# A change to a kernel

A Trainium2 kernel in raw Bass. Each change is traced through the code before it is run; then its result is given, and at the end why.

## The inputs

From the reference program:

~~~python
D_MODEL = 1024
BATCH = 1
SEQ = 1024
DEPTH = 1
CHUNK = 64
N_MIXERS = 2
N_FOX = (DEPTH + N_MIXERS - 1) // N_MIXERS
N_S5 = DEPTH // N_MIXERS
FOX_HEADS = 16
FOX_HEAD_DIM = 64
FOX_WIDTH = FOX_HEADS * FOX_HEAD_DIM
Q_BLOCK = 128
FORGET_BIAS_INIT = 2.0
S5_WIDTH = D_MODEL
S5_GROUP = 16
S5_GROUPS = S5_WIDTH // S5_GROUP
S5_STATE = 64
DT_MIN = 1e-3
DT_MAX = 1e-1
PLE_DIM = 256
RMS_EPS = 1e-6
NEG_INF = -1e30
kernel_name = "fox_s5_interleaved_sandwich_ple"
~~~

The reference program's inputs, by name, type and shape:

~~~text
x: float32 [1, 1024, 1024]
p: float32 [1, 1, 1024, 256]
ln_pre: float32 [1, 1024]
ln_post: float32 [1, 1024]
fox_w_in: float32 [1, 1024, 4112]
fox_b_f: float32 [1, 16]
fox_w_out: float32 [1, 1024, 1024]
s5_w_in: float32 [0, 1024, 2048]
s5_lambda_re: float32 [0, 64, 64]
s5_lambda_im: float32 [0, 64, 64]
s5_log_dt: float32 [0, 64]
s5_b_re: float32 [0, 64, 64, 16]
s5_b_im: float32 [0, 64, 64, 16]
s5_c_re: float32 [0, 64, 16, 64]
s5_c_im: float32 [0, 64, 16, 64]
s5_d: float32 [0, 1024]
s5_w_glu: float32 [0, 1024, 1024]
s5_b_glu: float32 [0, 1024]
s5_w_out: float32 [0, 1024, 1024]
ple_w_proj: float32 [1, 256, 1024]
ple_w_gate: float32 [1, 1024, 1024]
ple_b_gate: float32 [1, 1024]
~~~

## The kernel

This version passes the check below. Parts that the changes do not touch are left out, as marked.

~~~python
from contextlib import ExitStack
import numpy as np
import concourse.bass as bass
from concourse import mybir
from concourse.alu_op_type import AluOpType as ALU
F32 = mybir.dt.float32
F32R = mybir.dt.float32r
BF16 = mybir.dt.bfloat16
ACT = mybir.ActivationFunctionType
P = 128
D = 1024
T = 1024
KT = D // P
TT = T // P
HEADS = 16
HD = 64
PAIRS = HEADS // 2
QUADS = HEADS // 4
VC = 4 * HD + 4
PLE = 256
PK = PLE // P
EPS = 1e-6
NEG = -1e30
BIG = 3e38
HALF = 512
GW = 256
GROUPS = T // GW
UNITS = 2 * GROUPS
SCALE = HD ** -0.5
MMS = 3
W_HALF = (0, 1, 0)
M_HALF = (0, 0, 1)
BLOCK = KT * MMS
QK_BLOCKS = 4
U_Z = 2 * PAIRS
U_Y = U_Z + KT
U_G = U_Y + KT
U_END = U_G + KT
CHUNKS = [(g, r, c) for g in range(GROUPS) for r in range(2) for c in range(g + 1)]
NCH = len(CHUNKS)
LAG = CHUNKS.index((GROUPS - 1, 0, 0))
def chunks_until(g, r):
    return CHUNKS.index((g, r, g)) + 1
FILL = (8, 8, 18, 18, 14, 14, 8, 8)
FILL_TO = [sum(FILL[:j + 1]) for j in range(TT)]
def step_order(first=False, last=False):
    def chunks_of(j):
        g = GROUPS - 1 if j < 2 else (j - 2) // 2
        back = int(j < 2)
        return [] if first and back else [(back, n) for n, (a, r, _) in enumerate(CHUNKS) if (a, r) == (g, j % 2)]
    order, filled = [], 0
    def fill(until):
        nonlocal filled
        while filled < until and not last:
            m1 = min(until, (filled // BLOCK + 1) * BLOCK)
            order.append(("fill", filled, m1))
            filled = m1
            if filled % BLOCK == 0:
                order.append(("block", filled // BLOCK - 1))
    if first:
        fill(BLOCK)
    for j in range(TT):
        mine = chunks_of(j)
        following = chunks_of(j + 1) if j + 1 < TT else [(0, LAG)]
        order.append(("logits", j))
        start = filled
        for q, chunk in enumerate(mine):
            ahead = mine[q + 1] if q + 1 < len(mine) else following[0] if j % 2 == 0 else None
            if ahead:
                order.append(("turn", *ahead))
            if q == 0:
                order.append(("exp", j))
            fill(start + (FILL_TO[j] - start) * (q + 1) // len(mine))
            order.append(("weigh", *chunk))
        if not mine:
            order.append(("exp", j))
            fill(FILL_TO[j])
        order.append(("scale", j))
        if j % 2 and following:
            order.append(("turn", *following[0]))
    return order
TAIL = [x for n in range(LAG, NCH) for x in
        ([("turn", 0, n + 1)] if n + 1 < NCH else []) +
        [("fill", (n - LAG) * 2 * BLOCK // (NCH - LAG), (n + 1 - LAG) * 2 * BLOCK // (NCH - LAG)), ("weigh", 0, n)]]
def key_width(j):
    w = (j + 1) * P
    return w, (1 if w <= HALF else 2)
PLACES = 4
PLACE_W = [(TT - PLACES + 1 + s) * P for s in range(PLACES)]
PLACE_AT = [sum(PLACE_W[:s]) for s in range(PLACES)]
HEAD_W = sum(PLACE_W)
def build(nc, x_nat, x_t, wv, w_all, w_ple, p_t, f_bias, g_pre, g_post, b_gate, scratch, out_t):
    with ExitStack() as ctx:
        def sb(name, shape, dt):
            return ctx.enter_context(nc.sbuf_tensor(name, shape, dt))
        def sem(name):
            return ctx.enter_context(nc.semaphore(name))
        xh = sb("xh", [P, KT, T], F32R)
        xl = sb("xl", [P, KT, T], F32R)
        qk = sb("qk", [P, 2, 4, T], F32R)
        vs = sb("vs", [P, TT, 2, P], F32R)
        pt = sb("pt", [P, 2, 2, 2, GW], F32R)
        wraw = sb("wraw", [P, KT * P], F32)
        wsp = sb("wsp", [P, 2, 2, KT * P], F32R)
        vo = sb("vo", [P, PAIRS, T], F32)
# ... lines 106 to 120 left out
        oc = sb("oc", [P, 2, GW], F32)
        ps = ctx.enter_context(nc.psum_tensor("ps", [P, 8, HALF], F32))
        SB, TB, OB, PB = 0, 4, 6, 7
# ... lines 124 to 136 left out
        def f32(ap):
            return ap.bitcast(F32)
        def banks(bank, n=2):
            return ps[:, bank:bank + n, :].rearrange("p b n -> p (b n)")
        def lp_at(r, j):
            at = r * HEAD_W + PLACE_AT[j % PLACES]
            return lp[:, at:at + (j + 1) * P]
# ... lines 144 to 147 left out
        ple_in = [sem(f"ple_in{i}") for i in range(2)]
        out_done = [sem(f"out_done{i}") for i in range(2)]
        p_in = [sem(f"p_in{i}") for i in range(PK)]
        (vecs_in, w_in, cb_in, gates_out) = map(sem, ("vecs_in", "w_in", "cb_in", "gates_out"))
        (zeros_set, const_set, x_hi, x_lo, wv_hi, wv_lo, wv_used, v_ready, v_used_act, v_used_dve) = map(sem, (
            "zeros_set", "const_set", "x_hi", "x_lo", "wv_hi", "wv_lo", "wv_used", "v_ready", "v_used_act", "v_used_dve"))
        (squares, col_act, col_dve, diag_set, rstd_spread, rstd_set, fl_turned, gate_act, gate_dve) = map(sem, (
            "squares", "col_act", "col_dve", "diag_set", "rstd_spread", "rstd_set", "fl_turned", "gate_act", "gate_dve"))
        (w_hi, w_lo, block_ready, block_scaled, block_hi, block_lo) = map(sem, (
            "w_hi", "w_lo", "block_ready", "block_scaled", "block_hi", "block_lo"))
        (logits_ready, logits_set, probs_set, sums_inverted, probs_scaled) = map(sem, (
            "logits_ready", "logits_set", "probs_set", "sums_inverted", "probs_scaled"))
        (turned, pt_hi, pt_lo, pv_done, o_copied, o_added, vs_hi, vs_lo) = map(sem, (
            "turned", "pt_hi", "pt_lo", "pv_done", "o_copied", "o_added", "vs_hi", "vs_lo"))
        (chunk_ready, z_scaled, z_sig, z_mul, oz_set, oz_hi, oz_lo, p_hi, p_lo) = map(sem, (
            "chunk_ready", "z_scaled", "z_sig", "z_mul", "oz_set", "oz_hi", "oz_lo", "p_hi", "p_lo"))
        (y_set, sq_set, sq_added, sum_ready, x1_scaled, x1_set, x1_hi, x1_lo) = map(sem, (
            "y_set", "sq_set", "sq_added", "sum_ready", "x1_scaled", "x1_set", "x1_hi", "x1_lo"))
        (ple_hi, ple_lo, ple_ready, g_sig, g_mul, g_add, sq_clear) = map(sem, (
            "ple_hi", "ple_lo", "ple_ready", "g_sig", "g_mul", "g_add", "sq_clear"))
        act_passed, dve_passed = sem("act_passed"), sem("dve_passed")
        block = ctx.enter_context(nc.Block())
        def later(c):
            return not (isinstance(c, int) and c < 2)
        def wait_apart(eng, passed):
            eng.sem_inc(passed, 1)
        @block.sync
        def _(sp):
            def load_w(u, first=False):
                if not first:
                    sp.wait_ge(w_lo, u)
                sp.dma_start(wraw[:], w_all[bass.ds(u, 1), :, :].rearrange("o p n -> p (o n)")).then_inc(w_in, 16)
            def load_gates(pr):
                for r in range(2):
                    sp.dma_start(cb[:, r, :], scratch[bass.ds(pr * 2 + r, 1), :].to_broadcast([P, T])).then_inc(cb_in, 16)
            for i, v in enumerate((g_pre, g_post, b_gate)):
                sp.dma_start(vecs[:, i, :], v).then_inc(vecs_in, 16)
            sp.dma_start(bf[:], f_bias).then_inc(vecs_in, 16)
            sp.dma_start(vo[:, 0, :], x_t[0, :, :]).then_inc(x_in[0], 16)
            sp.dma_start(wv_raw[0], wv[0, :, :, :]).then_inc(wv_in[0], 16)
            for k in range(1, KT):
                sp.dma_start(vo[:, k, :], x_t[k, :, :]).then_inc(x_in[k], 16)
            sp.dma_start(wv_raw[1], wv[1, :, :, :]).then_inc(wv_in[1], 16)
            load_w(0, first=True)
# ... lines 192 to 205 left out
            with sp.Fori(0, PAIRS - 1) as pr:
# ... lines 207 to 209 left out
                load_gates(pr + 1)
            sp.wait_ge(logits_set, PAIRS * 2 * TT)
            for k in range(PK):
                sp.dma_start(cb[:, k, :], p_t[k, :, :]).then_inc(p_in[k], 16)
# ... lines 214 to 216 left out
            def load_ple(c, par):
                if later(c):
                    sp.wait_ge(ple_lo, c - 1)
                sp.dma_start(ple_raw[par], w_ple[bass.ds(c, 1), :, :].rearrange("o p n -> p (o n)")).then_inc(ple_in[par], 16)
            load_ple(0, 0)
            load_ple(1, 1)
# ... lines 223 to 226 left out
            def store(c, par):
                sp.wait_ge(g_add, c + 1)
                sp.dma_start(out_t[bass.ds(c, 1), :, :].rearrange("o p n -> p (o n)"), work[par]).then_inc(out_done[par], 16)
            with sp.Fori(0, KT // 2 - 1) as i:
                for h in range(2):
                    load_w(i * 2 + U_G + 2 + h)
                    load_ple(i * 2 + 2 + h, h)
                    store(i * 2 + h, h)
            for c in (KT - 2, KT - 1):
                store(c, c % 2)
            for par in range(2):
                sp.wait_ge(out_done[par], KT // 2 * 16)
        @block.gpsimd
        def _(pool):
            nc.gpsimd.memset(zeros[:], 0.0).then_inc(zeros_set, 1)
            nc.gpsimd.memset(ones[:], 1.0).then_inc(const_set, 1)
            pool.wait_ge(zeros_set, 1)
            nc.gpsimd.affine_select(out=ident[:], in_=zeros[:], compare_op=ALU.not_equal, fill=1.0, base=0,
                                    pattern=[[-1, P]], channel_multiplier=1).then_inc(const_set, 1)
            nc.gpsimd.affine_select(out=mask16[:], in_=zeros[:], compare_op=ALU.is_ge, fill=NEG, base=0,
                                    pattern=[[-1, P]], channel_multiplier=1).then_inc(const_set, 1)
            pool.wait_ge(const_set, 2)
            nc.gpsimd.tensor_copy(ident16[:], ident[:]).then_inc(const_set, 1)
            with pool.Fori(0, PAIRS) as pr:
                for g in range(GROUPS):
                    for r in range(2):
                        head = slice(HD * r, HD * r + HD)
                        if g == 0 and r == 0:
                            pool.wait_ge(vs_lo, (pr + 1) * 2)
                        pool.wait_ge(o_copied, pr * UNITS + 2 * g + r + 1)
                        dst = vo[head, bass.ds(pr, 1), g * GW:(g + 1) * GW].rearrange("p o n -> p (o n)")
                        nc.gpsimd.tensor_tensor(dst, oc[head, 0, :], oc[head, 1, :], ALU.add).then_inc(o_added, 1)
            pool.wait_ge(o_added, PAIRS * UNITS)
            def gate_o(c, par):
                pool.wait_ge(z_mul, c + 1)
                o = vo[:, bass.ds(c, 1), :].rearrange("p o n -> p (o n)")
                nc.gpsimd.tensor_tensor(o, o, work[par], ALU.mult).then_inc(oz_set, 1)
            with pool.Fori(0, KT // 2) as i:
                for h in range(2):
                    gate_o(i * 2 + h, h)
            for c in range(KT):
                pool.wait_ge(x_res_in[c % 2], (c // 2 + 1) * 16)
                pool.wait_ge(x1_scaled, c + 1)
                nc.gpsimd.tensor_tensor(vo[:, c, :], vo[:, c, :], x_res[c % 2], ALU.add).then_inc(x1_set, 1)
        @block.tensor
        def _(pe):
            mm = nc.tensor.matmul
            pe.wait_ge(const_set, 4)
            def v_chunk(c):
                for k in range(KT):
                    pe.wait_ge(x_lo, k + 1)
                    if k % 2 == 0:
                        pe.wait_ge(wv_lo, c * (KT // 2) + k // 2 + 1)
                    for t in range(TT):
                        if k == 0 and not isinstance(c, int):
                            pe.wait_ge((v_used_act, v_used_dve)[t % 2], (c - 1) * (TT // 2) + t // 2 + 1)
                        for n in range(MMS):
                            m = mm(ps[:, t, 0:VC], (xh, xl)[M_HALF[n]][:, k, t * P:(t + 1) * P], wv_sp[:, k, W_HALF[n], :],
                                   start=(k == 0 and n == 0), stop=(k == KT - 1 and n == MMS - 1))
                        if k == KT - 1:
                            m.then_inc(v_ready, 1)
                    if k % 2 and k < KT - 1:
                        m.then_inc(wv_used, 1)
            v_chunk(0)
# ... lines 291 to 294 left out
            def spread_rstd():
                for n in range(2):
                    m = mm(ps[:, 2 + n, :], ones[:], diag[:, 4 * n:4 * n + 4, :].rearrange("p t n -> p (t n)"),
                           start=True, stop=True)
                m.then_inc(rstd_spread, 1)
# ... lines 300 to 304 left out
            def project(par, n, m0, m1, bank):
                for m in range(m0, m1):
                    k, e = divmod(m, MMS)
                    last = mm(ps[:, bank, :], wsp[:, par, W_HALF[e], k * P:(k + 1) * P],
                              (xh, xl)[M_HALF[e]][:, k, n * HALF:(n + 1) * HALF], start=(m == 0), stop=(m == BLOCK - 1))
                return last
            def qk_part(pr, f0, f1):
                b, m0 = divmod(f0, BLOCK)
                if m0 == 0:
                    if b % 2 == 0:
                        pe.wait_ge(w_lo, pr * 2 + b // 2 + 1)
                    if not (isinstance(pr, int) and pr == 0 and b == 0):
                        pe.wait_ge(block_lo, pr * QK_BLOCKS + b)
                last = project(b // 2, b % 2, m0, m0 + f1 - f0, PB)
                if m0 + f1 - f0 == BLOCK:
                    last.then_inc(block_ready, 1)
            for b in range(QK_BLOCKS):
                qk_part(0, b * BLOCK, (b + 1) * BLOCK)
            def logits(pr, par, j, first):
                w, nb = key_width(j)
                part = w // nb
                cols = max(part, 2 * P)
                if j == 0:
                    pe.wait_ge(block_lo, (pr + 1) * QK_BLOCKS)
                if not first:
                    pe.wait_ge(logits_set, pr * 2 * TT + 2 * j)
                for e in range(MMS):
                    for b in range(nb):
                        for r in range(2):
                            head = slice(HD * r, HD * r + HD)
                            mm(ps[:, SB + 2 * r + b, 0:cols], qk[head, par, W_HALF[e], j * P:(j + 1) * P],
                               qk[head, par, 2 + M_HALF[e], b * part:b * part + cols],
                               start=(e == 0), stop=(e == MMS - 1 and b < nb - 1), skip_group_check=True)
                for r in range(2):
                    mm(ps[:, SB + 2 * r + nb - 1, part - P:part], ident16[:], mask16[:], start=False, stop=True,
                       skip_group_check=True).then_inc(logits_ready, 1)
            def turn(pr, n):
                g, r, c = CHUNKS[n]
                if c == 0:
                    pe.wait_ge(probs_scaled, pr * 2 * TT + (2 * g + 1) * 2 + r + 1)
                if not isinstance(pr, int) or pr * NCH + n >= 2:
                    pe.wait_ge(pt_lo, pr * NCH + n - 1)
                for i in range(2):
                    for q in range(2):
                        key, query = 2 * c + i, 2 * g + q
                        src = zeros[:] if key > query else lp_at(r, query)[:, key * P:(key + 1) * P]
                        m = nc.tensor.transpose(ps[:, TB + n % 2, i * GW + q * P:i * GW + (q + 1) * P], src, ident[:])
                m.then_inc(turned, 1)
            def weigh(pr, n):
                g, r, c = CHUNKS[n]
                if c == 0:
                    if g == 0 and r == 0:
                        pe.wait_ge(vs_lo, pr * 2 + 1)
                    if not (isinstance(pr, int) and pr == 0 and g == 0 and r == 0):
                        pe.wait_ge(o_copied, pr * UNITS + 2 * g + r)
                if g == 1 and r == 0 and c == 1:
                    pe.wait_ge(vs_lo, pr * 2 + 2)
                pe.wait_ge(pt_lo, pr * NCH + n + 1)
                for i in range(2):
                    for h in range(2):
                        m = mm(ps[:, OB, 0:GW], vs[:, 2 * c + i, r, :], pt[:, n % 2, h, i, :],
                               start=(c == 0 and i == 0 and h == 0), stop=(c == g and i == 1 and h == 1))
                m.then_inc(pv_done, 1)
            def step(pr, par, first=False, last=False):
                for what, *a in step_order(first, last):
                    if what == "logits":
                        logits(pr, par, a[0], first and a[0] == 0)
                    elif what == "turn":
                        turn(pr - a[0], a[1])
                    elif what == "fill":
                        qk_part(pr + 1, a[0], a[1])
                    elif what == "weigh":
                        weigh(pr - a[0], a[1])
# ... lines 378 to 382 left out
            for what, *a in TAIL:
# ... lines 384 to 387 left out
                else:
                    if a[0] == 0:
                        pe.wait_ge(logits_set, PAIRS * 2 * TT)
                        pe.wait_ge(w_lo, U_Z + 1)
                    n, m0 = divmod(a[0], BLOCK)
                    m = project(0, n, m0, m0 + a[1] - a[0], n)
                    if a[1] == 2 * BLOCK:
                        m.then_inc(chunk_ready, 1)
            def whole(u, par, split=None):
                pe.wait_ge(w_lo, u + 1)
                for n in range(2):
                    for k in range(KT):
                        if split is not None and n == 0:
                            pe.wait_ge(split, k + 1)
                        last = project(par, n, k * MMS, (k + 1) * MMS, 2 * par + n)
                last.then_inc(chunk_ready, 1)
            whole(U_Z + 1, 1)
            with pe.Fori(1, KT // 2) as i:
# ... lines 406 to 419 left out
            def embed(c, par):
                pe.wait_ge(ple_lo, c + 1)
                for n in range(2):
                    for m in range(PK * MMS):
                        k, e = divmod(m, MMS)
                        last = mm(ps[:, 4 + 2 * par + n, :], ple_sp[:, par, W_HALF[e], k * P:(k + 1) * P],
                                  p_sp[:, M_HALF[e], k, n * HALF:(n + 1) * HALF],
                                  start=(m == 0), stop=(m == PK * MMS - 1))
                last.then_inc(ple_ready, 1)
            pe.wait_ge(p_lo, PK)
            embed(0, 0)
# ... lines 431 to 443 left out
        def _(act):
            A = nc.scalar.activation
            act.wait_ge(vecs_in, 4 * 16)
            def wv_split(c, par, kk, c_int):
                if kk == 0:
                    act.wait_ge(wv_in[par], (c_int // 2 + 1) * 16)
                if c_int > 0:
                    if kk < KT // 2 - 1:
                        act.wait_ge(wv_used, (c_int - 1) * (KT // 2 - 1) + kk + 1)
                    else:
                        act.wait_ge(v_ready, c_int * TT)
                A(wv_sp[:, 2 * kk:2 * kk + 2, 0, :], wv_raw[par][:, 2 * kk:2 * kk + 2, :], ACT.Copy).then_inc(wv_hi, 1)
            for k in range(KT):
                act.wait_ge(x_in[k], 16)
                A(xh[:, k, :], vo[:, k, :], ACT.Copy, scale=g_pre_sb[:, k:k + 1]).then_inc(x_hi, 1)
                if k % 2 == 0:
                    wv_split(0, 0, k // 2, 0)
# ... lines 461 to 465 left out
            def root(which):
                act.wait_ge(col_dve, which * 5 + 1)
                A(col[:, 3, :], col[:, 1, :], ACT.Ln).then_inc(col_act, 1)
                act.wait_ge(col_act, which * 2 + 1)
                A(col[:, 2, :], col[:, 3, :], ACT.Exp, scale=-0.5).then_inc(col_act, 1)
            root(0)
            for c in range(QUADS):
# ... lines 473 to 477 left out
                for t in range(0, TT, 2):
                    act.wait_ge(v_ready, c * TT + t + 1)
                    A(vo[:, 2 * c:2 * c + 2, t * P:(t + 1) * P], ps[:, t, 0:2 * P].rearrange("p (a n) -> p a n", a=2),
                      ACT.Copy, scale=col[:, 2, t:t + 1])
                    A(fl[:, t, 4 * c:4 * c + 4], ps[:, t, 2 * P:VC], ACT.Copy, scale=col[:, 2, t:t + 1]).then_inc(v_used_act, 1)
                if c + 1 < QUADS:
                    wv_split(c + 1, (c + 1) % 2, KT // 2 - 1, c + 1)
            def w_split(u, par, before, count):
                act.wait_ge(w_in, (u + 1) * 16)
                if before is not None:
                    act.wait_ge(before, count)
                A(wsp[:, par, 0, :], wraw[:], ACT.Copy).then_inc(w_hi, 1)
            w_split(0, 0, None, 0)
            w_split(1, 1, None, 0)
# ... lines 492 to 495 left out
            def block_split(pr, par, b):
                act.wait_ge(block_scaled, pr * QK_BLOCKS + b + 1)
                A(qk[:, par, 2 * (b // 2), (b % 2) * HALF:(b % 2 + 1) * HALF], ps[:, PB, :], ACT.Copy).then_inc(block_hi, 1)
            for b in range(QK_BLOCKS):
                block_split(0, 0, b)
                if b == 1:
                    w_split(2, 0, block_ready, 2)
            def exp(pr, j):
                for r in range(2):
                    act.wait_ge(logits_set, pr * 2 * TT + 2 * j + r + 1)
                    A(lp_at(r, j), lp_at(r, j), ACT.Exp, scale=-1.0, bias=nmax[:, 2 * j + r:2 * j + r + 1],
                      accum_out=rsum[:, 2 * j + r:2 * j + r + 1]).then_inc(probs_set, 1)
            def turned_hi(pr, n):
                act.wait_ge(turned, pr * NCH + n + 1)
                if not isinstance(pr, int) or pr * NCH + n >= 2:
                    act.wait_ge(pv_done, pr * NCH + n - 1)
                A(pt[:, n % 2, 0, :, :], ps[:, TB + n % 2, :].rearrange("p (i n) -> p i n", i=2), ACT.Copy).then_inc(pt_hi, 1)
            def o_copy(pr, n):
                g, r, c = CHUNKS[n]
                if c < g:
                    return
                unit = pr * UNITS + 2 * g + r
                act.wait_ge(pv_done, pr * NCH + n + 1)
                if not isinstance(pr, int) or unit >= 2:
                    act.wait_ge(o_added, unit - 1)
                head = slice(HD * r, HD * r + HD)
                A(oc[head, 0, :], ps[0:HD, OB, 0:GW], ACT.Copy)
                A(oc[head, 1, :], ps[HD:P, OB, 0:GW], ACT.Copy).then_inc(o_copied, 1)
            def v_split(pr, first):
                if not first:
                    act.wait_ge(pv_done, pr * NCH)
                for t0, t1 in ((0, 2), (2, TT)):
                    src = vo[:, bass.ds(pr, 1), t0 * P:t1 * P].rearrange("p o (s d) -> p (o s) d", d=HD)
                    wait_apart(act, act_passed)
                    A(vs[:, t0:t1, :, 0:HD].rearrange("p t r d -> p (t r) d"), src, ACT.Copy).then_inc(vs_hi, 1)
            def step(pr, par, first=False, last=False):
                for what, *a in step_order(first, last):
                    if what == "logits":
                        if a[0] == 0:
                            w_split(pr * 2 + 3, 1, block_ready, (pr + 1) * QK_BLOCKS)
                        if a[0] == 2:
                            v_split(pr, first)
                        if a[0] == 5 and not last:
                            w_split(pr * 2 + 4, 0, block_ready, (pr + 1) * QK_BLOCKS + 2)
                    elif what == "exp":
                        exp(pr, a[0])
                    elif what == "turn":
                        turned_hi(pr - a[0], a[1])
                    elif what == "block":
                        block_split(pr + 1, 1 - par, a[0])
                    elif what == "weigh":
                        o_copy(pr - a[0], a[1])
# ... lines 548 to 559 left out
            def z_chunk(c, par):
                act.wait_ge(chunk_ready, c + 1)
                w_split(c + U_Z + 2, par, None, 0)
                act.wait_ge(z_scaled, c + 1)
                if later(c):
                    act.wait_ge(oz_set, c - 1)
                A(work[par], banks(2 * par), ACT.Sigmoid).then_inc(z_sig, 1)
            act.wait_ge(o_copied, PAIRS * UNITS)
            z_chunk(0, 0)
            z_chunk(1, 1)
# ... lines 570 to 575 left out
            for k in range(KT):
                act.wait_ge(oz_set, k + 1)
                A(xh[:, k, :], vo[:, k, :], ACT.Copy).then_inc(oz_hi, 1)
            def y_chunk(c, par):
                act.wait_ge(chunk_ready, c + KT + 1)
                y = vo[:, bass.ds(c, 1), :].rearrange("p o n -> p (o n)")
                wait_apart(act, act_passed)
                A(y, banks(2 * par), ACT.Copy).then_inc(y_set, 1)
                w_split(c + U_Y + 2, par, None, 0)
                act.wait_ge(y_set, c + 1)
                if later(c):
                    act.wait_ge(sq_added, c - 1)
                wait_apart(act, act_passed)
                A(work[par], y, ACT.Square).then_inc(sq_set, 1)
            y_chunk(0, 0)
# ... lines 591 to 595 left out
            def ple_split(c, par):
                act.wait_ge(ple_in[par], (c - par + 2) * 8)
                if later(c):
                    act.wait_ge(ple_ready, c - 1)
                A(ple_sp[:, par, 0, :], ple_raw[par], ACT.Copy).then_inc(ple_hi, 1)
            ple_split(0, 0)
            ple_split(1, 1)
            for k in range(KT):
                act.wait_ge(x1_set, k + 1)
                A(xh[:, k, :], vo[:, k, :], ACT.Copy).then_inc(x1_hi, 1)
            def g_chunk(c, par, more=True):
                act.wait_ge(chunk_ready, c + 2 * KT + 1)
                if more:
                    w_split(c + U_G + 2, par, None, 0)
                    ple_split(c + 2, par)
                if later(c):
                    act.wait_ge(out_done[par], (c - par) * 8)
                wait_apart(act, act_passed)
                A(work[par], banks(2 * par), ACT.Sigmoid,
                  bias=b_gate_sb[:, bass.ds(c, 1)]).then_inc(g_sig, 1)
            g_chunk(0, 0)
            g_chunk(1, 1)
# ... lines 618 to 623 left out
        def _(dve):
            tt, ts, stt = nc.vector.tensor_tensor, nc.vector.tensor_scalar, nc.vector.scalar_tensor_tensor
            def lo(out, whole, hi, done):
                tt(out, whole, f32(hi), ALU.subtract).then_inc(done, 1)
            def factors(which, sums, ready, count):
                n = which * 5
                mean, factor, work_ = (col[:, i, :] for i in (1, 2, 3))
                dve.wait_ge(ready, count)
                ts(mean, sums, 1.0 / D, EPS, ALU.mult, ALU.add).then_inc(col_dve, 1)
                dve.wait_ge(col_act, which * 2 + 2)
                tt(work_, factor, factor, ALU.mult).then_inc(col_dve, 1)
                dve.wait_ge(col_dve, n + 2)
                tt(work_, work_, mean, ALU.mult).then_inc(col_dve, 1)
                dve.wait_ge(col_dve, n + 3)
                ts(work_, work_, -0.5, 1.5, ALU.mult, ALU.add).then_inc(col_dve, 1)
                dve.wait_ge(col_dve, n + 4)
                tt(factor, factor, work_, ALU.mult).then_inc(col_dve, 1)
# ... lines 641 to 645 left out
            def wv_lo_part(c, kk):
                dve.wait_ge(wv_hi, c * (KT // 2) + kk + 1)
                k = slice(2 * kk, 2 * kk + 2)
                lo(wv_sp[:, k, 1, :], wv_raw[c % 2][:, k, :], wv_sp[:, k, 0, :], wv_lo)
            for k in range(KT):
                dve.wait_ge(x_hi, k + 1)
                stt(out=xl[:, k, :], in0=vo[:, k, :], scalar=g_pre_sb[:, k:k + 1], in1=f32(xh[:, k, :]),
                    op0=ALU.mult, op1=ALU.subtract).then_inc(x_lo, 1)
                if k % 2 == 0:
                    wv_lo_part(0, k // 2)
            factors(0, col[:, 0, :], squares, TT)
            for c in range(QUADS):
                if c + 1 < QUADS:
                    for kk in range(KT // 2 - 1):
                        wv_lo_part(c + 1, kk)
                for t in range(1, TT, 2):
                    dve.wait_ge(v_ready, c * TT + t + 1)
                    ts(vo[:, 2 * c:2 * c + 2, t * P:(t + 1) * P], ps[:, t, 0:2 * P].rearrange("p (a n) -> p a n", a=2),
                       col[:, 2, t:t + 1], None, ALU.mult)
                    ts(fl[:, t, 4 * c:4 * c + 4], ps[:, t, 2 * P:VC], col[:, 2, t:t + 1], None, ALU.mult).then_inc(v_used_dve, 1)
                if c + 1 < QUADS:
                    wv_lo_part(c + 1, KT // 2 - 1)
            def w_split(u, par):
                dve.wait_ge(w_hi, u + 1)
                lo(wsp[:, par, 1, :], wraw[:], wsp[:, par, 0, :], w_lo)
            w_split(0, 0)
            w0, w1, w2, w3 = gate_work
            dve.wait_ge(fl_turned, 1)
            ts(w1, ps[0:HEADS, 0:2, :].rearrange("p b n -> p (b n)"), bf[:], None, ALU.add).then_inc(gate_dve, 1)
            dve.wait_ge(gate_dve, 1)
            stt(out=w2, in0=w1, scalar=-1.0, in1=w1, op0=ALU.mult, op1=ALU.min).then_inc(gate_dve, 1)
            w_split(1, 1)
            dve.wait_ge(rstd_spread, 1)
            nc.vector.tensor_copy(rstd_b[:], banks(2)).then_inc(rstd_set, 1)
            dve.wait_ge(gate_act, 2)
            stt(out=w2, in0=w1, scalar=0.0, in1=w3, op0=ALU.min, op1=ALU.subtract).then_inc(gate_dve, 1)
            nc.vector.memset(w0, 1.0).then_inc(gate_dve, 1)
            dve.wait_ge(gate_dve, 4)
            nc.vector.tensor_tensor_scan(w1, w0, w2, 0.0, ALU.mult, ALU.add).then_inc(gate_dve, 1)
            dve.wait_ge(gate_dve, 5)
            ts(w0, w1, -1.0 / SCALE, None, ALU.mult).then_inc(gate_dve, 1)
            def block_scale(pr, b):
                dve.wait_ge(block_ready, pr * QK_BLOCKS + b + 1)
                tt(ps[:, PB, :], ps[:, PB, :], rstd_b[:, (b % 2) * HALF:(b % 2 + 1) * HALF], ALU.mult).then_inc(block_scaled, 1)
            def block_rest(pr, par, b):
                dve.wait_ge(block_hi, pr * QK_BLOCKS + b + 1)
                half = slice((b % 2) * HALF, (b % 2 + 1) * HALF)
                lo(qk[:, par, 2 * (b // 2) + 1, half], ps[:, PB, :], qk[:, par, 2 * (b // 2), half], block_lo)
            dve.wait_ge(rstd_set, 1)
            for b in range(QK_BLOCKS):
                block_scale(0, b)
                block_rest(0, 0, b)
                if b == 1:
                    w_split(2, 0)
            def logits(pr, j, first):
                w, nb = key_width(j)
                if j == 0:
                    dve.wait_ge(cb_in, (pr + 1) * 32)
                for r in range(2):
                    if j >= PLACES:
                        dve.wait_ge(turned, pr * NCH + chunks_until((j - PLACES) // 2, r))
                    elif not first:
                        dve.wait_ge(turned, (pr - 1) * NCH + chunks_until((j + PLACES) // 2, r))
                    dve.wait_ge(logits_ready, pr * 2 * TT + 2 * j + r + 1)
                    wait_apart(dve, dve_passed)
                    src = ps[:, SB + 2 * r:SB + 2 * r + nb, 0:w // nb]
                    nc.vector.tensor_tensor_reduce(
                        out=lp_at(r, j).rearrange("p (b n) -> p b n", b=nb), in0=src,
                        in1=cb[:, r, 0:w].rearrange("p (b n) -> p b n", b=nb), scale=-SCALE, scalar=BIG,
                        op0=ALU.add, op1=ALU.min, accum_out=nmax[:, 2 * j + r:2 * j + r + 1]).then_inc(logits_set, 1)
            def scale(pr, j):
                for r in range(2):
                    n = 2 * j + r
                    dve.wait_ge(probs_set, pr * 2 * TT + n + 1)
                    nc.vector.reciprocal(rinv[:, n:n + 1], rsum[:, n:n + 1]).then_inc(sums_inverted, 1)
                for r in range(2):
                    n = 2 * j + r
                    dve.wait_ge(sums_inverted, pr * 2 * TT + n + 1)
                    ts(lp_at(r, j), lp_at(r, j), rinv[:, n:n + 1], None, ALU.mult).then_inc(probs_scaled, 1)
            def turned_lo(pr, n):
                dve.wait_ge(pt_hi, pr * NCH + n + 1)
                lo(pt[:, n % 2, 1, :, :], ps[:, TB + n % 2, :].rearrange("p (i n) -> p i n", i=2), pt[:, n % 2, 0, :, :], pt_lo)
            def v_split(pr):
                for i, (t0, t1) in enumerate(((0, 2), (2, TT))):
                    dve.wait_ge(vs_hi, pr * 2 + i + 1)
                    src = vo[:, bass.ds(pr, 1), t0 * P:t1 * P].rearrange("p o (s d) -> p (o s) d", d=HD)
                    v = vs[:, t0:t1, :, :].rearrange("p t r d -> p (t r) d")
                    lo(v[:, :, HD:P], src, v[:, :, 0:HD], vs_lo)
            def step(pr, par, first=False, last=False):
                waiting = None
                for what, *a in step_order(first, last):
                    if what == "logits":
                        if a[0] == 0:
                            w_split(pr * 2 + 3, 1)
                        if a[0] == 2:
                            v_split(pr)
                        if a[0] == 5 and not last:
                            w_split(pr * 2 + 4, 0)
                        logits(pr, a[0], first)
                    elif what == "scale":
                        scale(pr, a[0])
                    elif what == "turn":
                        turned_lo(pr - a[0], a[1])
                    elif what == "block":
                        block_scale(pr + 1, a[0])
                        waiting = a[0]
                        continue
                    elif what == "fill" and waiting is None:
                        continue
                    if waiting is not None:
                        block_rest(pr + 1, 1 - par, waiting)
                        waiting = None
                if waiting is not None:
                    block_rest(pr + 1, 1 - par, waiting)
            step(0, 0, first=True)
            with dve.Fori(0, (PAIRS - 2) // 2) as i:
                step(i * 2 + 1, 1)
                step(i * 2 + 2, 0)
            step(PAIRS - 1, (PAIRS - 1) % 2, last=True)
            for what, *a in TAIL:
                if what == "turn":
                    turned_lo(PAIRS - 1, a[1])
            def z_chunk(c, par):
                w_split(c + U_Z + 2, par)
                z = banks(2 * par)
                dve.wait_ge(chunk_ready, c + 1)
                tt(z, z, rstd_b[:], ALU.mult).then_inc(z_scaled, 1)
                dve.wait_ge(z_sig, c + 1)
                tt(work[par], z, work[par], ALU.mult).then_inc(z_mul, 1)
            z_chunk(0, 0)
            z_chunk(1, 1)
            for k in range(PK):
                dve.wait_ge(p_hi, k + 1)
                lo(p_sp[:, 1, k, :], cb[:, k, :], p_sp[:, 0, k, :], p_lo)
            with dve.Fori(1, KT // 2) as i:
                for h in range(2):
                    z_chunk(i * 2 + h, h)
            for k in range(KT):
                dve.wait_ge(oz_hi, k + 1)
                lo(xl[:, k, :], vo[:, k, :], xh[:, k, :], oz_lo)
            nc.vector.memset(sq_sum, 0.0).then_inc(sq_clear, 1)
            dve.wait_ge(sq_clear, 1)
            def y_chunk(c, par):
                w_split(c + U_Y + 2, par)
                dve.wait_ge(sq_set, c + 1)
                if not (isinstance(c, int) and c == 0):
                    dve.wait_ge(sq_added, c)
                tt(sq_sum, sq_sum, work[par], ALU.add).then_inc(sq_added, 1)
            y_chunk(0, 0)
            y_chunk(1, 1)
            with dve.Fori(1, KT // 2) as i:
                for h in range(2):
                    y_chunk(i * 2 + h, h)
            factors(1, ps[:, 6, 0:TT], sum_ready, 1)
            def ple_split(c, par):
                dve.wait_ge(ple_hi, c + 1)
                lo(ple_sp[:, par, 1, :], ple_raw[par], ple_sp[:, par, 0, :], ple_lo)
            ple_split(0, 0)
            ple_split(1, 1)
            dve.wait_ge(rstd_spread, 2)
            nc.vector.tensor_copy(rstd_b[:], banks(2)).then_inc(rstd_set, 1)
            dve.wait_ge(rstd_set, 2)
            for c in range(KT + 2):
                if c < KT:
                    y = vo[:, c, :]
                    stt(out=y, in0=y, scalar=g_post_sb[:, c:c + 1], in1=rstd_b[:], op0=ALU.mult,
                        op1=ALU.mult).then_inc(x1_scaled, 1)
                if c >= 2:
                    dve.wait_ge(x1_hi, c - 1)
                    lo(xl[:, c - 2, :], vo[:, c - 2, :], xh[:, c - 2, :], x1_lo)
            def g_chunk(c, par, more=True):
                if more:
                    w_split(c + U_G + 2, par)
                    ple_split(c + 2, par)
                dve.wait_ge(ple_ready, c + 1)
                dve.wait_ge(g_sig, c + 1)
                tt(work[par], banks(4 + 2 * par), work[par], ALU.mult).then_inc(g_mul, 1)
                dve.wait_ge(g_mul, c + 1)
                x1 = vo[:, bass.ds(c, 1), :].rearrange("p o n -> p (o n)")
                tt(work[par], work[par], x1, ALU.add).then_inc(g_add, 1)
            g_chunk(0, 0)
            g_chunk(1, 1)
            with dve.Fori(1, KT // 2 - 1) as i:
                for h in range(2):
                    g_chunk(i * 2 + h, h)
            g_chunk(KT - 2, 0, more=False)
            g_chunk(KT - 1, 1, more=False)
def chunks_of_columns(w):
    k, n = w.shape
    return np.ascontiguousarray(w.reshape(k // P, P, n // P, P).transpose(2, 1, 0, 3).reshape(n // P, P, k))
def kernel(**inputs):
    import concourse.bacc as bacc
    from concourse.bass_utils import run_bass_kernel_spmd
    a = {k: np.asarray(v) for k, v in inputs.items()}
# ... lines 840 to 861 left out
    aps = {n: nc.dram_tensor(n, v.shape, F32, kind="ExternalInput").ap() for n, v in arrays.items()}
    scratch = nc.dram_tensor("scratch", (HEADS, T), F32, kind="Internal").ap()
    out_t = nc.dram_tensor("out_t", (KT, P, T), F32, kind="ExternalOutput").ap()
# ... lines 865 to 869 left out
~~~

## The check

Each version is built for the chip and then run in the instruction-level simulator with its race detector on. The run must end, and the outputs must be finite and agree with the reference within bounds. A version can fail by a data race, a semaphore race, a deadlock, NaN or inf, wrong values, a read of memory that it has not written, or a refusal by the build. The simulator fills memory that was never written with NaN and refuses most reads of bytes that still belong to an earlier tile.

## Change 1, to the kernel above

~~~diff
--- before.py
+++ after.py
@@ -41,7 +41,7 @@
 LAG = CHUNKS.index((GROUPS - 1, 0, 0))
 def chunks_until(g, r):
     return CHUNKS.index((g, r, g)) + 1
-FILL = (8, 8, 18, 18, 14, 14, 8, 8)
+FILL = (12, 12, 24, 12, 12, 12, 6, 6)
 FILL_TO = [sum(FILL[:j + 1]) for j in range(TT)]
 def step_order(first=False, last=False):
     def chunks_of(j):
@@ -61,25 +61,26 @@
         fill(BLOCK)
     for j in range(TT):
         mine = chunks_of(j)
-        following = chunks_of(j + 1) if j + 1 < TT else [(0, LAG)]
+        following = chunks_of(j + 1) if j % 2 == 0 else []
         order.append(("logits", j))
-        start = filled
+        start, parts = filled, len(mine) + 1
+        share = lambda q: start + max(0, FILL_TO[j] - start) * q // parts
+        if j % 2:
+            order.append(("scale", j - 1))
+        elif mine:
+            fill(share(1))
+            order.append(("turn", *mine[0]))
+        order.append(("exp", j))
         for q, chunk in enumerate(mine):
-            ahead = mine[q + 1] if q + 1 < len(mine) else following[0] if j % 2 == 0 else None
-            if ahead:
+            for ahead in (mine + following)[q + 1:q + 2]:
                 order.append(("turn", *ahead))
-            if q == 0:
-                order.append(("exp", j))
-            fill(start + (FILL_TO[j] - start) * (q + 1) // len(mine))
+            fill(share(q + 2))
             order.append(("weigh", *chunk))
-        if not mine:
-            order.append(("exp", j))
-            fill(FILL_TO[j])
-        order.append(("scale", j))
-        if j % 2 and following:
-            order.append(("turn", *following[0]))
+        fill(FILL_TO[j])
+        if j % 2:
+            order.append(("scale", j))
     return order
-TAIL = [x for n in range(LAG, NCH) for x in
+TAIL = [("turn", 0, LAG)] + [x for n in range(LAG, NCH) for x in
         ([("turn", 0, n + 1)] if n + 1 < NCH else []) +
         [("fill", (n - LAG) * 2 * BLOCK // (NCH - LAG), (n + 1 - LAG) * 2 * BLOCK // (NCH - LAG)), ("weigh", 0, n)]]
 def key_width(j):
@@ -165,7 +166,7 @@
             "y_set", "sq_set", "sq_added", "sum_ready", "x1_scaled", "x1_set", "x1_hi", "x1_lo"))
         (ple_hi, ple_lo, ple_ready, g_sig, g_mul, g_add, sq_clear) = map(sem, (
             "ple_hi", "ple_lo", "ple_ready", "g_sig", "g_mul", "g_add", "sq_clear"))
-        act_passed, dve_passed = sem("act_passed"), sem("dve_passed")
+        act_passed, dve_passed, pool_passed = map(sem, ("act_passed", "dve_passed", "pool_passed"))
         block = ctx.enter_context(nc.Block())
         def later(c):
             return not (isinstance(c, int) and c < 2)
@@ -247,27 +248,74 @@
                                     pattern=[[-1, P]], channel_multiplier=1).then_inc(const_set, 1)
             pool.wait_ge(const_set, 2)
             nc.gpsimd.tensor_copy(ident16[:], ident[:]).then_inc(const_set, 1)
-            with pool.Fori(0, PAIRS) as pr:
-                for g in range(GROUPS):
-                    for r in range(2):
-                        head = slice(HD * r, HD * r + HD)
-                        if g == 0 and r == 0:
-                            pool.wait_ge(vs_lo, (pr + 1) * 2)
-                        pool.wait_ge(o_copied, pr * UNITS + 2 * g + r + 1)
-                        dst = vo[head, bass.ds(pr, 1), g * GW:(g + 1) * GW].rearrange("p o n -> p (o n)")
-                        nc.gpsimd.tensor_tensor(dst, oc[head, 0, :], oc[head, 1, :], ALU.add).then_inc(o_added, 1)
+            def w_split(u, par):
+                pool.wait_ge(w_hi, u + 1)
+                nc.gpsimd.tensor_tensor(wsp[:, par, 1, :], wraw[:], f32(wsp[:, par, 0, :]), ALU.subtract).then_inc(w_lo, 1)
+            for u in range(3):
+                w_split(u, u % 2)
+            def v_split(pr, first):
+                if not first:
+                    pool.wait_ge(o_added, pr * UNITS)
+                for i, (t0, t1) in enumerate(((0, 2), (2, TT))):
+                    pool.wait_ge(vs_hi, pr * 2 + i + 1)
+                    src = vo[:, bass.ds(pr, 1), t0 * P:t1 * P].rearrange("p o (s d) -> p (o s) d", d=HD)
+                    v = vs[:, t0:t1, :, :].rearrange("p t r d -> p (t r) d")
+                    wait_apart(pool, pool_passed)
+                    nc.gpsimd.tensor_tensor(v[:, :, HD:P], src, f32(v[:, :, 0:HD]), ALU.subtract).then_inc(vs_lo, 1)
+            def o_add(pr, n, split):
+                g, r, c = CHUNKS[n]
+                if c < g:
+                    return
+                head = slice(HD * r, HD * r + HD)
+                pool.wait_ge(*split)
+                pool.wait_ge(o_copied, pr * UNITS + 2 * g + r + 1)
+                dst = vo[head, bass.ds(pr, 1), g * GW:(g + 1) * GW].rearrange("p o n -> p (o n)")
+                wait_apart(pool, pool_passed)
+                nc.gpsimd.tensor_tensor(dst, oc[head, 0, :], oc[head, 1, :], ALU.add).then_inc(o_added, 1)
+            def step(pr, first=False, last=False):
+                for what, *a in step_order(first, last):
+                    if what == "logits":
+                        if a[0] == 0:
+                            if not first:
+                                pool.wait_ge(o_added, pr * UNITS - 2)
+                            w_split(pr * 2 + 3, 1)
+                            split = w_lo, pr * 2 + 4
+                        if a[0] == 2:
+                            v_split(pr, first)
+                            split = vs_lo, pr * 2 + 2
+                        if a[0] == 5 and not last:
+                            pool.wait_ge(o_added, pr * UNITS + 3)
+                            w_split(pr * 2 + 4, 0)
+                            split = w_lo, pr * 2 + 5
+                    elif what == "weigh":
+                        o_add(pr - a[0], a[1], split)
+            step(0, first=True)
+            with pool.Fori(1, PAIRS - 1) as pr:
+                step(pr)
+            step(PAIRS - 1, last=True)
+            for what, *a in TAIL:
+                if what == "weigh":
+                    o_add(PAIRS - 1, a[1], (vs_lo, PAIRS * 2))
             pool.wait_ge(o_added, PAIRS * UNITS)
             def gate_o(c, par):
+                w_split(c + U_Z + 2, par)
                 pool.wait_ge(z_mul, c + 1)
                 o = vo[:, bass.ds(c, 1), :].rearrange("p o n -> p (o n)")
+                wait_apart(pool, pool_passed)
                 nc.gpsimd.tensor_tensor(o, o, work[par], ALU.mult).then_inc(oz_set, 1)
             with pool.Fori(0, KT // 2) as i:
                 for h in range(2):
                     gate_o(i * 2 + h, h)
+            with pool.Fori(0, KT // 2) as i:
+                for h in range(2):
+                    w_split(i * 2 + h + U_Y + 2, h)
             for c in range(KT):
                 pool.wait_ge(x_res_in[c % 2], (c // 2 + 1) * 16)
                 pool.wait_ge(x1_scaled, c + 1)
                 nc.gpsimd.tensor_tensor(vo[:, c, :], vo[:, c, :], x_res[c % 2], ALU.add).then_inc(x1_set, 1)
+            with pool.Fori(0, KT // 2 - 1) as i:
+                for h in range(2):
+                    w_split(i * 2 + h + U_G + 2, h)
         @block.tensor
         def _(pe):
             mm = nc.tensor.matmul
@@ -665,16 +713,11 @@
                     ts(fl[:, t, 4 * c:4 * c + 4], ps[:, t, 2 * P:VC], col[:, 2, t:t + 1], None, ALU.mult).then_inc(v_used_dve, 1)
                 if c + 1 < QUADS:
                     wv_lo_part(c + 1, KT // 2 - 1)
-            def w_split(u, par):
-                dve.wait_ge(w_hi, u + 1)
-                lo(wsp[:, par, 1, :], wraw[:], wsp[:, par, 0, :], w_lo)
-            w_split(0, 0)
             w0, w1, w2, w3 = gate_work
             dve.wait_ge(fl_turned, 1)
             ts(w1, ps[0:HEADS, 0:2, :].rearrange("p b n -> p (b n)"), bf[:], None, ALU.add).then_inc(gate_dve, 1)
             dve.wait_ge(gate_dve, 1)
             stt(out=w2, in0=w1, scalar=-1.0, in1=w1, op0=ALU.mult, op1=ALU.min).then_inc(gate_dve, 1)
-            w_split(1, 1)
             dve.wait_ge(rstd_spread, 1)
             nc.vector.tensor_copy(rstd_b[:], banks(2)).then_inc(rstd_set, 1)
             dve.wait_ge(gate_act, 2)
@@ -695,8 +738,6 @@
             for b in range(QK_BLOCKS):
                 block_scale(0, b)
                 block_rest(0, 0, b)
-                if b == 1:
-                    w_split(2, 0)
             def logits(pr, j, first):
                 w, nb = key_width(j)
                 if j == 0:
@@ -725,22 +766,10 @@
             def turned_lo(pr, n):
                 dve.wait_ge(pt_hi, pr * NCH + n + 1)
                 lo(pt[:, n % 2, 1, :, :], ps[:, TB + n % 2, :].rearrange("p (i n) -> p i n", i=2), pt[:, n % 2, 0, :, :], pt_lo)
-            def v_split(pr):
-                for i, (t0, t1) in enumerate(((0, 2), (2, TT))):
-                    dve.wait_ge(vs_hi, pr * 2 + i + 1)
-                    src = vo[:, bass.ds(pr, 1), t0 * P:t1 * P].rearrange("p o (s d) -> p (o s) d", d=HD)
-                    v = vs[:, t0:t1, :, :].rearrange("p t r d -> p (t r) d")
-                    lo(v[:, :, HD:P], src, v[:, :, 0:HD], vs_lo)
             def step(pr, par, first=False, last=False):
                 waiting = None
                 for what, *a in step_order(first, last):
                     if what == "logits":
-                        if a[0] == 0:
-                            w_split(pr * 2 + 3, 1)
-                        if a[0] == 2:
-                            v_split(pr)
-                        if a[0] == 5 and not last:
-                            w_split(pr * 2 + 4, 0)
                         logits(pr, a[0], first)
                     elif what == "scale":
                         scale(pr, a[0])
@@ -766,7 +795,6 @@
                 if what == "turn":
                     turned_lo(PAIRS - 1, a[1])
             def z_chunk(c, par):
-                w_split(c + U_Z + 2, par)
                 z = banks(2 * par)
                 dve.wait_ge(chunk_ready, c + 1)
                 tt(z, z, rstd_b[:], ALU.mult).then_inc(z_scaled, 1)
@@ -786,7 +814,6 @@
             nc.vector.memset(sq_sum, 0.0).then_inc(sq_clear, 1)
             dve.wait_ge(sq_clear, 1)
             def y_chunk(c, par):
-                w_split(c + U_Y + 2, par)
                 dve.wait_ge(sq_set, c + 1)
                 if not (isinstance(c, int) and c == 0):
                     dve.wait_ge(sq_added, c)
@@ -815,7 +842,6 @@
                     lo(xl[:, c - 2, :], vo[:, c - 2, :], xh[:, c - 2, :], x1_lo)
             def g_chunk(c, par, more=True):
                 if more:
-                    w_split(c + U_G + 2, par)
                     ple_split(c + 2, par)
                 dve.wait_ge(ple_ready, c + 1)
                 dve.wait_ge(g_sig, c + 1)
~~~

### Trace

1. Hunks in order.
 - `FILL` gets new numbers, and so does `FILL_TO`.
 - `step_order` is rebuilt: pair-wise `scale`, a leading `turn` at even j, and `share`. `TAIL` gains a leading `("turn", 0, LAG)`.
 - `pool_passed` is a new semaphore.
 - The Pool block is rewritten. It now does the low halves of `wsp` (`w_lo`) and `vs` (`vs_lo`), and follows `step_order`/`TAIL` for `o_add`.
 - Vector loses `w_split` and `v_split` everywhere.

2. Fill totals. 12+12+24+12+12+12+6+6 = 96 = 4 blocks of 24, as before. `FILL_TO` is 12,24,48,60,72,84,90,96. With `first`, 24 are filled before j=0, and `max(0, ...)` keeps `share` from going backward. At j=2, start=24 and parts=2, so fills run to 36 and then 48. ACT's j=5 `w_split(..., block_ready, (pr+1)*4+2)` needs 48, met at j=2. The last fill reaches 96 at j=7, before the next `logits` waits for `block_lo`. The counts agree.

3. Turn order. Groups have chunks g0: 0,1; g1: 2..5; g2: 6..11; g3: 12..19.
 - j=0 turns 12, then 13..15 and 16 (via `following`), and weighs 12..15.
 - j=1 turns 17..19 and weighs 16..19.
 - j=2 turns 0, then 1, and weighs 0. j=3 weighs 1. j=4 turns 2,3,4.
 - j=7 ends after chunk 11; chunk 12 comes at the next j=0 or first in `TAIL`.
 
 Every chunk is turned once and in order. `turned_hi` for n waits `pv_done >= n-1`, i.e. chunk n-2 weighed, and each turn n comes after weigh n-2.

4. Are probabilities scaled before a turn? Turn 0 waits `probs_scaled` 3 (g=0, r=0), and turn 1 waits 4. `scale(0)` and `scale(1)` both sit in j=1, before j=2. For g=3, `scale(7)` closes j=7 before turn 12. Scale of j-1 now follows logits j on Vector, but these use different `PLACES` slots, and its `probs_set` comes from the earlier `exp(j-1)`. No inversion.

5. Is an `lp` place overwritten early? `logits(2)` of a later pair waits for chunks 12..15 (r=0) and up to 19 (r=1), all turned in j=0,1. `logits(4)` waits for chunks 0 and 1, both turned in j=2. `logits(0)` waits for chunks to 11, turned in j=7. The `turned` waits still cover each reuse and can all be met.

6. Deferred `block_rest` on Vector. After `block`, the next event runs and then `block_rest`. The next PE fill that needs `block_lo` is a later event, and a following `fill` triggers the rest at once. `exp` and `weigh` fall through to it. No cycle.

7. Pool `w_split` sequence: u=0,1,2; steps give 3 (j=0), 4 (j=5), ..., 16 at pr=6, 17 at pr=7; `gate_o` gives 18..25; the next loop 26..33; the last 34..39. `U_END` is 40, so all are covered, with par u%2. `wraw` reload waits `w_lo >= u`, which follows Pool's read, which follows ACT's `w_hi`. The old `wsp` low half is protected because ACT waited for `block_ready` or `chunk_ready` before `w_hi`.

8. Pool blocking in order.
 - j=0 waits `o_added >= pr*8-2`: six units of the prior pair are issued by then.
 - j=2 waits pr*8: g3's two units come in j=0,1.
 - j=5 waits pr*8+3: units from j=2,3,4.
 
 All are earlier Pool instructions. `w_hi` for 2pr+3 comes from ACT's first action at j=0; for 2pr+4, from ACT at j=5, before any o_copy that could need a later `o_added`. PE block 2 waits `w_lo >= 2pr+4`, supplied at j=0. In the finish, ACT issues `w_split` before the sigmoid that feeds `z_mul`, matching `gate_o`. The x1 adds sit between u=33 and u=34, and ACT's `x1_set` wait precedes `g_chunk`. No loop of waits.

9. `vs` and `vo`. ACT waits `pv_done >= pr*20` before overwriting `vs`, and Pool follows through `vs_hi`, so PE's old reads are past. `o_add` for unit 0 writes `vo[pr]` after `vs_lo >= pr*2+2`, so both reads of `vo[pr]` are over. After j=5 `split` becomes `w_lo`, but the earlier unit already waited on `vs_lo`. `oc` reuse keeps ACT's `o_added` wait. PE's `vs_lo` waits are unchanged.

10. Waits lost with the Vector blocks. The serious one: `w_lo` 1 used to come from Vector after it drained the V banks, including bank 7 (t=7), which `qk_part` overwrites as `PB`. Now Pool sends it after ACT alone. Is bank 7 still being read? Before the qk blocks PE must turn `fl` (Vector waits `fl_turned` before it can send `block_lo` for block 0, which block 1 needs). That turn reads the odd columns of `fl`, which Vector writes with `v_used_dve` attached, after the `vo` read of the same bank. The wait line itself is left out, but a turn without it would already read unordered data in the passing version, since nothing else orders it. Banks 0 to 3 are held by the gate and `rstd` chain before `block_lo`.

11. Other lost `w_hi` waits on Vector. In z, the old Vector `w_split` came before the z reads, so `w_lo` never meant the z bank was free. In y, ACT reads the bank before `w_split`, and Pool's `w_lo` still follows that. In g, the split came before the sigmoid, as now. `ple_hi` follows `w_hi` on ACT. Buffer aliases in unprinted lines are not guessed at; late Pool writes to `vs` are behind ACT's exp of j=0,1 and so behind Vector's gate work.

12. Legality. Pool operands are `wraw`, `wsp`, `vo`, `vs`, `oc`, `work`, all SBUF, and the Trainium skill's PSUM page bars Pool only from PSUM. The fp32r output dtype equals the one Vector wrote; the skill does not say more about fp32r on Pool. The GPSIMD page warns that consecutive Pool instructions are no barrier between cores; each new one reads the same partitions it writes, and dependent ones carry a wait. One more semaphore stays below the 256 on the core, of which some are reserved. Affine register expressions match those used on other engines.

13. Weighing. No fault is found. The riskiest new access is PE writing bank 7 on Pool's `w_lo`, closed by the `fl` turn that depends on `v_used_dve`, partly through an unprinted line; next is `o_add` into `vo`, closed by `pool.wait_ge(*split)`. The forecast is that the version passes.

Verdict before the run: it passes the check (chance of passing: 80 in 100).

### Result

The version passed the check.

## Why change 1 passed

A near version failed with a data race:

~~~text
RaceCondition: Serialization hazard (Pool instruction with Q7 core 0 reading SBUF partitions 64-79 then Pool instruction with Q7 core 4 reading SBUF partitions 64-79): the earlier instruction is Pool instruction #18 and engine Pool is only synchronized with Pool instructions through #17 when the current instruction issues; two Q7 cores both reading, or both writing, the same 16 SBUF partitions at the same time can corrupt data and hang the Pool engine (seen on trn2 hardware). Make the Pool engine wait for the earlier instruction's completion before it issues the current one.
Earlier instruction:
[cut]
~~~

From that version to this one (the hunks that bear on the fault; 2 others are left out):

~~~diff
--- before.py
+++ after.py
@@ -254,19 +254,22 @@
             for u in range(3):
                 w_split(u, u % 2)
-            def v_split(pr):
+            def v_split(pr, first):
+                if not first:
+                    pool.wait_ge(o_added, pr * UNITS)
                 for i, (t0, t1) in enumerate(((0, 2), (2, TT))):
                     pool.wait_ge(vs_hi, pr * 2 + i + 1)
                     src = vo[:, bass.ds(pr, 1), t0 * P:t1 * P].rearrange("p o (s d) -> p (o s) d", d=HD)
                     v = vs[:, t0:t1, :, :].rearrange("p t r d -> p (t r) d")
+                    wait_apart(pool, pool_passed)
                     nc.gpsimd.tensor_tensor(v[:, :, HD:P], src, f32(v[:, :, 0:HD]), ALU.subtract).then_inc(vs_lo, 1)
-            def o_add(pr, n):
+            def o_add(pr, n, split):
                 g, r, c = CHUNKS[n]
                 if c < g:
                     return
                 head = slice(HD * r, HD * r + HD)
-                if g == 0 and r == 0:
-                    pool.wait_ge(vs_lo, (pr + 1) * 2)
+                pool.wait_ge(*split)
                 pool.wait_ge(o_copied, pr * UNITS + 2 * g + r + 1)
                 dst = vo[head, bass.ds(pr, 1), g * GW:(g + 1) * GW].rearrange("p o n -> p (o n)")
+                wait_apart(pool, pool_passed)
                 nc.gpsimd.tensor_tensor(dst, oc[head, 0, :], oc[head, 1, :], ALU.add).then_inc(o_added, 1)
             def step(pr, first=False, last=False):
@@ -274,11 +277,17 @@
                     if what == "logits":
                         if a[0] == 0:
+                            if not first:
+                                pool.wait_ge(o_added, pr * UNITS - 2)
                             w_split(pr * 2 + 3, 1)
+                            split = w_lo, pr * 2 + 4
                         if a[0] == 2:
-                            v_split(pr)
+                            v_split(pr, first)
+                            split = vs_lo, pr * 2 + 2
                         if a[0] == 5 and not last:
+                            pool.wait_ge(o_added, pr * UNITS + 3)
                             w_split(pr * 2 + 4, 0)
+                            split = w_lo, pr * 2 + 5
                     elif what == "weigh":
-                        o_add(pr - a[0], a[1])
+                        o_add(pr - a[0], a[1], split)
             step(0, first=True)
             with pool.Fori(1, PAIRS - 1) as pr:
@@ -287,5 +296,5 @@
             for what, *a in TAIL:
                 if what == "weigh":
-                    o_add(PAIRS - 1, a[1])
+                    o_add(PAIRS - 1, a[1], (vs_lo, PAIRS * 2))
             pool.wait_ge(o_added, PAIRS * UNITS)
             def gate_o(c, par):
~~~

The easiest break is on Pool's own queue. The rule comes from the message: two Q7 cores must not both read, or both write, the same 16 partitions at once. Cores are counted from an operand's start partition, and `head = slice(HD * r, HD * r + HD)` starts at 64 for r=1, so core 0 serves 64-79. A full-height `w_split` or `v_split` gives 64-79 to core 4.

The near version's message shows core 0 then core 4 on 64-79. That is likely an r=1 `o_add` followed by a full-height subtract; the message does not name the pair.

Here waits stand in both directions. Before full-height work:
- j=0: `pool.wait_ge(o_added, pr * UNITS - 2)` covers units through g=2, r=1 of the prior pair.
- j=2: `pool.wait_ge(o_added, pr * UNITS)` covers its g=3 units.
- j=5: `pool.wait_ge(o_added, pr * UNITS + 3)` covers units 0 to 2.

Before half-height work, `pool.wait_ge(*split)` waits for the latest full-height subtract: `w_lo` 2pr+4, `vs_lo` 2pr+2, then `w_lo` 2pr+5. The last pair skips j=5, and `TAIL` passes `vs_lo` 16. Two `o_add`s with different `r` use disjoint halves, and two with the same `r` give each core the same partitions.

The old kernel had no full-height splits on Pool, and `pool.wait_ge(o_added, PAIRS * UNITS)` preceded `gate_o`.

The trace in hindsight. The outcome was right, but the hazard was closed by an incomplete reason. Step 12 says "each new one reads the same partitions it writes, and dependent ones carry a wait". Those words miss independent instructions whose start partitions differ: two cores reading the same 16 partitions is a hazard without any data dependence. Step 8 counted the three `o_added` waits correctly, but only as possible deadlocks; step 9 took `split` only as protection for `vo`. Recounted, the fills, turns, units and u=0 to 39 hold. Step 9's "After j=5 `split` becomes `w_lo`" fails for the last pair, where it stays `vs_lo` 16. Step 10 rests on a left-out line for the `fl` turn. The pass settles its bank 7 doubt for the simulator; the chip is not run.

To carry over. When full-height Pool work is moved in among Pool instructions that start at partition 64, map Q7 cores from each operand's start partition. Check for a completion wait in both directions, even where no data passes between the instructions.
